# Transformer block with three-branch attention and a routed mixture-of-experts layer

A Trainium2 kernel in Tile, and a series of changes to it. Each change is traced through the code, then its result is given.

The kernel normalises and modulates 256 tokens, forms sliding, compressed and full attention branches, merges them through gates, and then sends the tokens through 32 experts in groups of four. Outside `overflow`, weights stream as chunks of up to 2048 columns from the sync queue into slots of the pool `keep`, handed out in turn by `chunk`; products that need more precision split an operand into a high and a low F32R tile. Matmuls write PSUM tiles handed out by `bank`, from one pool for the front part and a second pool for the experts, and the vector and scalar engines evacuate them. Tile generates the semaphores from the reads and writes of each tile, and `issue_after` adds ordering edges on one engine's queue. Each expert takes 64 token slots, and `overflow` handles experts that were chosen by more tokens.

## The inputs

The reference program's inputs, by name, type and shape:

~~~text
x: float32 [1, 256, 1024]
c: float32 [1, 1024]
w_ada: float32 [1, 1024, 6144]
b_ada: float32 [1, 6144]
g_mix: float32 [1, 1024]
g_ffn: float32 [1, 1024]
g_final: float32 [1024]
w_in: float32 [1, 1024, 4120]
cmp_pos: float32 [1, 2, 32, 64]
cmp_w1: float32 [1, 2, 2048, 256]
cmp_w2: float32 [1, 2, 256, 64]
sinks: float32 [1, 8]
rel_tab: float32 [32, 16]
w_branch: float32 [1, 2, 512, 1024]
w_out: float32 [1, 1024, 1024]
w_router: float32 [1, 1024, 32]
b_router: float32 [1, 32]
w_up: float32 [1, 32, 1024, 2048]
b_up: float32 [1, 32, 2048]
w_down: float32 [1, 32, 1024, 1024]
b_down: float32 [1, 32, 1024]
~~~

## The kernel

This version passes the check below. Parts that the changes do not touch are left out, as marked.

~~~python
import math
from contextlib import ExitStack, nullcontext
import numpy as np
import concourse.bass as bass
import concourse.tile as tile
from concourse import mybir
from concourse._compat import with_exitstack
F32 = mybir.dt.float32
F32R = mybir.dt.float32r
BF = mybir.dt.bfloat16
I32 = mybir.dt.int32
U32 = mybir.dt.uint32
AF = mybir.ActivationFunctionType
OP = mybir.AluOpType
PSUM = bass.MemoryType.PSUM
DRAM = bass.MemoryType.DRAM
S, D, E, H = 256, 1024, 32, 8
SL = 64
GRP = 4
MID = 16
SCALED = 8
NBASE = 9
NEG = -1e30
def _columns(*parts):
    d, o = {}, 0
    for n, w in parts:
        d[n] = (o, o + w)
        o += w
    return d, o
CP, CPW = _columns(("cond", 8), ("g_mix", 8), ("g_ffn", 8), ("b_router", 32), ("pos", 32), ("w_router", 256),
                   ("w2", 256), ("w_gate", 192), ("sinks", 8), ("b_ada", 48))
KC, KCW = _columns(("cmask", 32), ("bmask", 8), ("ident", 128), ("before", 128), ("slots", 64),
                   ("slot", 1), ("row", 1),
                   ("fold", 32))
def _bucket(n):
    n = np.maximum(n, 0)
    lr = np.log(np.maximum(n, 1).astype(np.float32) / np.float32(16)) / np.float32(math.log(8.0))
    large = 16 + (lr * np.float32(16)).astype(np.int32)
    return np.where(n < 16, n, np.minimum(large, 31))
# ... lines 40 to 42 left out
    def put(name, v):
        a, b = KC[name]
        k[:, a:b] = np.asarray(v, np.float32).reshape(128, b - a)
# ... lines 46 to 69 left out
    def pairs(a, b):
        return np.stack([a, b], axis=2).reshape(8, 128, 2048)
    def twos(a):
        return a.reshape(4, 2, 128, D).transpose(0, 2, 1, 3).reshape(4, 128, 2048)
    out["wada"] = c(np.concatenate([pairs(sc1, sh1), pairs(sc2, sh2), twos(ga1), twos(ga2)]))
    def quarters(a):
        return a.reshape(8, 128, 4, 256).transpose(2, 1, 0, 3).reshape(4, 128, 2048)
# ... lines 77 to 80 left out
    def heads(q):
        return q.reshape(D, 2, 4, 64).transpose(0, 2, 1, 3).reshape(D, 512)
# ... lines 83 to 103 left out
    def put(name, v):
        a, b = CP[name]
        cp[:, a:b] = v.reshape(128, b - a)
# ... lines 107 to 122 left out
_INS = ["x", "cpack", "kconst", "rel", "rows", "wada", "win1", "wks", "wing", "w1", "wbr", "wout",
        "wup", "wdn", "wlast"]
@with_exitstack
def tile_trunk(ctx: ExitStack, tc: tile.TileContext, A, out: bass.AP, dbg=None):
    nc = tc.nc
    V, ACT, PE, POOL = nc.vector, nc.scalar, nc.tensor, nc.gpsimd
    dbg = dbg or {}
    X = mybir.AxisListType.X
    keep = ctx.enter_context(tc.tile_pool(name="keep", bufs=1))
    dram = ctx.enter_context(tc.tile_pool(name="dram", bufs=1, space=DRAM))
    banks_of = [None, None]
    def bank(tag, shape):
        pool, tags = banks_of
        return pool.tile(shape, F32, name=tag, tag=tag, bufs=tags[tag])
    def fixed(shape, dt, name, tag=None):
        return keep.tile(shape, dt, name=name, tag=tag or name)
    BASE = [f"R{i}" for i in range(NBASE)]
    ALL = ["C"] + BASE + ["A", "F", "D", "H", "I", "G", "B", "E"]
# ... lines 141 to 143 left out
    def chunk(src, i, width=2048, slots=BASE, parts=1):
        n = order.setdefault(id(slots), [0])
        tag = slots[n[0] % len(slots)]
        if slots is ALL and n[0] == len(ALL) and once:
            tag = once.pop()
        else:
            n[0] += 1
        t = keep.tile([128, 2048], F32, name="chunk", tag=tag)
        for n in range(parts):
            cs = slice(n * width // parts, (n + 1) * width // parts)
            latest[0] = nc.sync.dma_start(t[:, cs], src[i][:, cs]).ins
        return t
# ... lines 156 to 171 left out
    def C(name):
        a, b = CP[name]
        return cp[:, a:b]
    def K(name):
        a, b = KC[name]
        return kc[:, a:b]
    ident = K("ident")
    def residual(i, q, slots):
        w = chunk(A["wada"], 16 + 4 * i + q, slots=slots).rearrange("p (b n) -> p b n", b=2)
        g = rg[:, i, 2 * q:2 * q + 2]
        for b in range(2):
            V.scalar_tensor_tensor(w[:, b], w[:, b], 1.0, condrow, op0=OP.mult, op1=OP.mult, accum_out=g[:, b:b + 1])
        V.tensor_tensor(g, g, C("b_ada")[:, 32 + 8 * i + 2 * q:34 + 8 * i + 2 * q], op=OP.add)
    def across(g, out, tag="pt"):
        for n in range(2):
            p = bank(tag, [128, 4, 128])
            for k in range(4):
                PE.transpose(p[:, k], g[:, 4 * n + k:4 * n + k + 1].to_broadcast([128, 128]), ident)
            ACT.copy(out[:, 512 * n:512 * n + 512], p.rearrange("p a b -> p (a b)"))
    def pow_half(pool, ss, name, tag=None):
        V.tensor_scalar(ss, ss, 1.0 / D, 1e-5, op0=OP.mult, op1=OP.add)
        r = pool.tile(ss.shape, F32, name=name, tag=tag or name)
        POOL.tensor_tensor(r, ss, half[:, 0:ss.shape[1]], op=OP.pow)
        return r
    with tc.tile_pool(name="front", bufs=1) as fr, tc.tile_pool(name="banks", bufs=1, space=PSUM) as ps:
        banks_of[:] = ps, {"z": 3, "two": 1, "pt": 2, "o": 1}
        def ptile():
            return bank("pt", [128, 512])
        parts = ["W0", "XT", "mTh", "E"]
        def split(src, n):
            tag = parts[0]
            parts.append(parts.pop(0))
            t = (fr if tag == "W0" else keep).tile([128, 2, 1024], F32R, name="hilo", tag=tag)
            hi, lo = t[:, 0], t[:, 1]
            ACT.copy(hi[:, 0:n], src)
            V.tensor_tensor(lo[:, 0:n], src, hi[:, 0:n].bitcast(F32), op=OP.subtract)
            return hi, lo
# ... lines 209 to 219 left out
        ss = fr.tile([128, 2], F32, name="ss1")
# ... lines 221 to 226 left out
        wrow = fr.tile([16, 384], F32, name="wrow", tag="PT", bufs=4)
        V.tensor_tensor(wrow, p[:16, :384], rel[0:16, 400:784], op=OP.add)
        wd = dram.tile([16, 384], F32, name="wd")
# ... lines 230 to 242 left out
        rrow = fr.tile([128, S], F32, name="rrow", tag="PT", bufs=4)
        ACT.copy(rrow, p)
        def norm(d2):
            V.tensor_tensor(xnT[:, 2 * d2:2 * d2 + 2], pts[d2].rearrange("p d a q -> p d (a q)"),
                            rrow[:, None, :].to_broadcast([128, 2, S]), op=OP.mult)
        def modulation(i, k, scale, shift, g):
            w = chunk(A["wada"], i * 8 + k).rearrange("p (b n) -> p b n", b=2)
            m = fr.tile([128, 2], F32, name="mod", bufs=2)
            for b in range(2):
                V.scalar_tensor_tensor(w[:, b], w[:, b], 1.0, condrow, op0=OP.mult, op1=OP.mult, accum_out=m[:, b:b + 1])
            V.tensor_scalar(scale[:, k:k + 1], m[:, 0:1], bada[:, 16 * i + k:16 * i + k + 1], g[:, k:k + 1],
                            op0=OP.add, op1=OP.mult)
            V.tensor_tensor(shift[:, k:k + 1], m[:, 1:2], bada[:, 16 * i + 8 + k:16 * i + 9 + k], op=OP.add)
        G1 = fr.tile([128, 8], F32, name="G1")
        sh1 = fr.tile([128, 8], F32, name="sh1")
# ... lines 258 to 262 left out
        def three(o, wh, wl, k, start, stop):
            PE.matmul(o, wh, hh[:, k], start=start, stop=False)
            PE.matmul(o, wl, hh[:, k], start=False, stop=False)
            PE.matmul(o, wh, hl[:, k], start=False, stop=stop)
        for k in range(8):
# ... lines 268 to 270 left out
            h = fr.tile([128, S], F32, name="h", tag="PT", bufs=4)
# ... lines 272 to 290 left out
        def hankel(j):
            t = fixed([128, 8, 256], F32, f"T{j}")
            with tc.issue_after(latest[0]):
                nc.sync.dma_start(t, bass.AP(tensor=wda.tensor, offset=wda.offset + j * 8 * 384,
                                             ap=[[1, 128], [384, 8], [1, 256]]))
            return t
        wks = chunk(A["wks"], 0, 1024)
        T = {1: hankel(1)}
        G = fixed([128, 2048], F32, "G")
# ... lines 300 to 305 left out
        def backwards(ap):
            return bass.AP(tensor=ap.tensor, offset=ap.offset + 127, ap=[list(z) for z in ap.ap[:-1]] + [[-1, 128]])
        def queries(t, z, m, eng):
            o = t.rearrange("p (a q) -> p a q", a=2)
            i = backwards(z[:, m].rearrange("p (a q) -> p a q", a=2))
            if eng:
                V.tensor_scalar(o, i, 0.125, None, op0=OP.mult)
            else:
                ACT.mul(o, i, 0.125)
# ... lines 315 to 321 left out
        bg = fr.tile([128, 2, 24], F32, name="bg")
# ... lines 323 to 330 left out
        pgs = fr.tile([128, 2, 128], F32, name="pgs", tag="PT", bufs=4)
# ... lines 332 to 339 left out
        for kv in range(2):
            kx = fr.tile([128, 2, S], F32, name="kx", tag="PT", bufs=4)
# ... lines 342 to 349 left out
            src = bass.AP(tensor=src.tensor, offset=src.offset,
                          ap=[list(src.ap[0]), [2, 16], [S, 2], [16, 15]])
            V.tensor_tensor(b[:, :, :, 0:15], src, pos[:, :, None, None].to_broadcast([128, 16, 2, 15]), op=OP.add)
            bl.append(b)
        oTh = fixed([128, 2, 4, S], F32R, "oTh", "A")
        oTl = fixed([128, 2, 4, S], F32R, "oTl", "F")
        nsink = fr.tile([128, 8], F32, name="nsink")
        V.tensor_scalar(nsink, C("sinks"), -1.0, None, op0=OP.mult)
        cmask = K("cmask").rearrange("p (a n) -> p a n", a=2)
        cneg = fr.tile([128, 2, 16], F32, name="cneg")
        V.tensor_scalar(cneg, cmask, -NEG, NEG, op0=OP.mult, op1=OP.add)
        def transposed(tiles, cols, eng):
            pt = bank("pt", [128, 4, 128])
            for i, t in enumerate(tiles):
                PE.transpose(pt[:, i, :], t[:, cols], ident)
            r = fr.tile([128, 4, 128], F32, name="PT", tag="PT", bufs=4)
            (V.tensor_copy if eng else ACT.copy)(r, pt)
            return r
        def put_o(br, qa, po):
            ACT.mul(oTh[:, br, :, qa], backwards(po), 0.5)
            V.scalar_tensor_tensor(oTl[:, br, :, qa], backwards(po), 0.5, oTh[:, br, :, qa].bitcast(F32), op0=OP.mult,
                                   op1=OP.subtract)
        wing = chunk(A["wing"], 0)
        def score(q, k, out):
            for g in range(2):
                PE.matmul(out(g), q(g), k(g), start=True, stop=True)
        def product(po, v, P, kc_, start, stop):
            pT = [transposed(P(g), slice(kc_ * 128, kc_ * 128 + 128), g) for g in range(2)]
            second = PE.matmul(po[64:128], v(1), pT[1], start=start, stop=stop).ins
            with tc.issue_after(second):
                PE.matmul(po[0:64], v(0), pT[0], start=start, stop=stop)
        def weights(a):
            n = 128 * (a + 1)
            j0 = 128 - 128 * a
            qa = slice(a * 128, a * 128 + 128)
            if a:
                Ps = [fixed([128, 4, 2, 256], F32, "P", "HI"[g]) for g in range(2)]
            else:
                P = fixed([128, 8, 2, 128], F32, "P", "E")
                Ps = [P[:, 4 * g:4 * g + 4] for g in range(2)]
            sm = fr.tile([128, 2, 8, 2], F32, name="sm", tag=f"sm{a}")
            for i in range(4):
                pS = bank("two", [128, 2, 2, 256])
                score(lambda g: qn[g * 64:g * 64 + 64, i, qa], lambda g: kk[g * 64:g * 64 + 64, :, 0:n],
                      lambda g: pS[:, g, :, 0:n])
                for g in range(2):
                    h = g * 4 + i
                    pr = Ps[g][:, i]
                    for br in range(2):
                        V.tensor_tensor_reduce(out=pr[:, br, 0:n], in0=pS[:, g, br, 0:n], in1=T[0][:, h, j0:256],
                                               scale=-1.0, scalar=3e38, op0=OP.add, op1=OP.min,
                                               accum_out=sm[:, 0, h, br:br + 1])
                        ACT.activation(pr[:, br, 0:n], pr[:, br, 0:n], AF.Exp, scale=-1.0,
                                       bias=sm[:, 0, h, br:br + 1], accum_out=sm[:, 1, h, br:br + 1])
            V.reciprocal(sm[:, 1], sm[:, 1])
            V.tensor_tensor(sm[:, 1], sm[:, 1], bg[:, a, 8:24].rearrange("p (b h) -> p h b", b=2), op=OP.mult)
            for br in range(2):
                for g in range(2):
                    for i in range(4):
                        V.tensor_scalar(Ps[g][:, i, br, 0:n], Ps[g][:, i, br, 0:n], sm[:, 1, g * 4 + i, br:br + 1],
                                        1.0, op0=OP.mult, op1=OP.mult)
            return Ps
        def values(a, po, Ps):
            for br in range(2):
                for kc_ in range(a + 1):
                    product(po, lambda g: vn[:, kc_, br * 128 + g * 64:br * 128 + g * 64 + 64],
                            lambda g: [Ps[g][:, i, br, :] for i in range(4)], kc_, br == 0 and kc_ == 0, False)
        def compressed(a, po):
            n = 128 * (a + 1)
            j0 = 128 - 128 * a
            qa = slice(a * 128, a * 128 + 128)
            pc = bank("two", [128, 4, 2, 16])
            for i in range(4):
                PE.matmul(pc[:, i], qn[:, i, qa], kb, start=True, stop=True)
            sc = fr.tile([128, 8, 16], F32, name="sc", tag="sc", bufs=2)
            cm = cmask[:, a, None, :].to_broadcast([128, 8, 16])
            V.tensor_tensor(sc, pc.rearrange("p i g n -> p (i g) n"), cneg[:, a, None, :].to_broadcast([128, 8, 16]),
                            op=OP.add)
            st = fr.tile([128, 2, 8], F32, name="st", bufs=2)
            V.tensor_reduce(st[:, 0], sc, X, OP.max)
            V.tensor_tensor(sc, sc, st[:, 0, :, None].to_broadcast([128, 8, 16]), op=OP.subtract)
            ACT.activation(sc, sc, AF.Exp)
            V.tensor_tensor(sc, sc, cm, op=OP.mult)
            V.tensor_reduce(st[:, 1], sc, X, OP.add)
            V.tensor_scalar(st[:, 1], st[:, 1], 1e-30, None, op0=OP.max)
            V.reciprocal(st[:, 1], st[:, 1])
            V.tensor_tensor(st[:, 1].rearrange("p (i g) -> p i g", i=4), st[:, 1].rearrange("p (i g) -> p i g", i=4),
                            bg[:, a, 0:8].rearrange("p (g i) -> p i g", g=2), op=OP.mult)
            V.tensor_tensor(sc, sc, st[:, 1, :, None].to_broadcast([128, 8, 16]), op=OP.mult)
            pt = bank("pt", [128, 128])
            PE.transpose(pt, sc.rearrange("p i n -> p (i n)"), ident)
            pcT = fr.tile([128, 128], F32, name="pcT", bufs=1)
            ACT.copy(pcT, pt)
            for i in range(4):
                PE.matmul(po[:, i, :], vb[:, i, :], pcT, start=False, stop=i == 3)
            put_o(0, qa, po)
        def sliding(a):
            n = 128 * (a + 1)
            j0 = 128 - 128 * a
            qa = slice(a * 128, a * 128 + 128)
            po = bank("o", [128, 4, 128])
            P = fixed([128, 8, n], F32, "Ps", "HI"[a])
            Ps = [P[:, 4 * g:4 * g + 4] for g in range(2)]
            sm = fr.tile([128, 3, 8], F32, name="sw", tag=f"sw{a}")
            for i in range(4):
                pS = bank("two", [128, 2, 2, 256])
                score(lambda g: qs[g * 64:g * 64 + 64, i, qa], lambda g: ks[g * 64:g * 64 + 64, 0:n],
                      lambda g: pS[:, g, 0, 0:n])
                for g in range(2):
                    h = g * 4 + i
                    pr = Ps[g][:, i, 0:n]
                    V.tensor_tensor_reduce(out=pr, in0=pS[:, g, 0, 0:n], in1=T[1][:, h, j0:256], scale=-1.0,
                                           scalar=nsink[:, h:h + 1], op0=OP.add, op1=OP.min,
                                           accum_out=sm[:, 0, h:h + 1])
                    ACT.activation(pr, pr, AF.Exp, scale=-1.0, bias=sm[:, 0, h:h + 1], accum_out=sm[:, 1, h:h + 1])
            V.tensor_tensor(sm[:, 2], sm[:, 0], C("sinks"), op=OP.add)
            ACT.activation(sm[:, 2], sm[:, 2], AF.Exp)
            V.tensor_tensor(sm[:, 1], sm[:, 1], sm[:, 2], op=OP.add)
            V.reciprocal(sm[:, 1], sm[:, 1])
            for g in range(2):
                for i in range(4):
                    V.tensor_scalar(Ps[g][:, i, 0:n], Ps[g][:, i, 0:n], sm[:, 1, g * 4 + i:g * 4 + i + 1], 1.0,
                                    op0=OP.mult, op1=OP.mult)
            for kc_ in range(a + 1):
                product(po, lambda g: vn[:, kc_, 256 + g * 64:256 + g * 64 + 64],
                        lambda g: [Ps[g][:, i] for i in range(4)], kc_, kc_ == 0, kc_ == a)
            put_o(1, qa, po)
        parts.remove("E")
        wh, wl = split(wks[:, 0:1024], 1024)
        p = bank("z", [128, S])
        for k in range(8):
            ms = slice(k * 128, k * 128 + 128)
            three(p, wh[:, ms], wl[:, ms], k, k == 0, k == 7)
        ACT.copy(ks, p)
        sliding(0)
        sliding(1)
        ph = bank("z", [128, 256])
        for hf in range(2):
            w1 = [chunk(A["w1"], 2 * hf + kv).rearrange("p (l n) -> p l n", l=8) for kv in range(2)]
            for l in range(8):
                lp = 8 * hf + l
# ... lines 491 to 494 left out
        hx = fr.tile([64, 256], F32, name="hx", tag="PT", bufs=4)
        hu = fr.tile([64, 256], F32, name="hu", tag="PT", bufs=4)
        ACT.copy(hx, ph[64:128])
        V.tensor_tensor(hx, ph[0:64], hx, op=OP.add)
        ACT.activation(hu, hx, AF.Square)
        V.tensor_scalar(hu, hu, 0.044715, 1.0, op0=OP.mult, op1=OP.add)
        V.tensor_tensor(hu, hu, hx, op=OP.mult)
        ACT.activation(hu, hu, AF.Tanh, scale=math.sqrt(2.0 / math.pi))
        V.scalar_tensor_tensor(hx, hu, 1.0, hx, op0=OP.add, op1=OP.mult)
        pt = bank("pt", [128, 2, 64])
        for b in range(2):
            PE.transpose(pt[:, b, :], hx[:, b * 128:(b + 1) * 128], ident[0:64, 0:64])
        hidk = fr.tile([128, 2, 32], F32, name="hidk")
        ACT.mul(hidk, pt[:, :, 0:32], 0.5)
        hidv = fr.tile([128, 2, 4, 32], F32, name="hidv", tag="PT", bufs=4)
        V.tensor_scalar(hidv, pt[:, :, None, 32:64].to_broadcast([128, 2, 4, 32]), 0.5, None, op0=OP.mult)
        w2 = C("w2").rearrange("p (v b n) -> p v b n", v=2, b=2)
        pk = bank("pt", [128, 64])
# ... lines 513 to 516 left out
        kb = fr.tile([128, 2, 16], F32, name="kb")
# ... lines 518 to 521 left out
        for b in range(2):
            PE.matmul(pv, hidv[:, b].rearrange("p i n -> p (i n)"), w2[:, 1, b, :], start=b == 0, stop=b == 1)
        V.tensor_tensor(vb, pv[:, None, :].to_broadcast([128, 8, 64]),
                        K("bmask")[:, :, None].to_broadcast([128, 8, 64]), op=OP.mult)
        vb = vb.rearrange("p (i g) d -> p i (g d)", i=4)
        T[0] = hankel(0)
        for a in range(2):
            po = bank("o", [128, 4, 128])
            values(a, po, weights(a))
            compressed(a, po)
        gm = [fixed([128, 2, 2, 512], F32, f"gm{i}", "DE"[i]) for i in range(2)]
        for q in range(4):
            pz = [bank("z", [128, 512]) for _ in range(2)]
            for c in range(2):
                w = (chunk(A["wing"], 2 * q + c) if q + c else wing).rearrange("p (f n) -> p f n", f=2)
                for f in range(2):
                    wh, wl = split(w[:, f], 1024)
                    for k2 in range(2):
                        k = 4 * c + 2 * f + k2
                        cs = slice(k2 * 512, k2 * 512 + 512)
                        for a in range(2):
                            ta = slice(a * 128, a * 128 + 128)
                            PE.matmul(pz[a], hh[:, k, ta], wh[:, cs], start=k == 0, stop=False)
                            PE.matmul(pz[a], hh[:, k, ta], wl[:, cs], start=False, stop=False)
                            PE.matmul(pz[a], hl[:, k, ta], wh[:, cs], start=False, stop=k == 7)
                if q > 1:
                    modulation(1, 2 * (q - 2) + c, G2, sh2, C("g_ffn"))
            for a in range(2):
                ACT.activation(gm[q // 2][:, q % 2, a], pz[a], AF.Tanh, scale=0.5)
        parts[:] = ["H", "I"] + [x for x in parts if x != "mTh"]
        mTh = fixed([128, 8, S], F32R, "mTh", "mTh")
        mTl = fixed([128, 8, S], F32R, "mTl", "B")
        g1b = fixed([128, D], F32, "g1b", "G")
        for h in range(2):
            t = gm[h]
            for b in range(2):
                pz = [bank(x, [128, 512]) for x in ("zz", "zo")[b]]
                w = chunk(A["wbr"], 2 * h + b).rearrange("p (f n) -> p f n", f=2)
                for f in range(2):
                    wh, wl = split(w[:, f], 1024)
                    for i2 in range(2):
                        i = 2 * f + i2
                        cs = slice(i2 * 512, i2 * 512 + 512)
                        for a in range(2):
                            ta = slice(a * 128, a * 128 + 128)
                            PE.matmul(pz[a], oTh[:, b, i, ta], wh[:, cs], start=i == 0, stop=False)
                            PE.matmul(pz[a], oTh[:, b, i, ta], wl[:, cs], start=False, stop=False)
                            PE.matmul(pz[a], oTl[:, b, i, ta], wh[:, cs], start=False, stop=i == 3)
                for a in range(2):
                    V.scalar_tensor_tensor(t[:, b, a], t[:, b, a], 1.0, pz[a], op0=OP.add, op1=OP.mult)
                residual(0, 2 * h + b, BASE)
                if h == 0:
                    modulation(1, 4 + b, G2, sh2, C("g_ffn"))
            for a in range(2):
                ta = slice(a * 128, a * 128 + 128)
                V.tensor_tensor(t[:, 0, a], t[:, 0, a], t[:, 1, a], op=OP.add)
                p = bank("pt", [128, 4, 128])
                for k in range(4):
                    PE.transpose(p[:, k], t[:, 0, a, k * 128:k * 128 + 128], ident)
                ACT.copy(mTh[:, 4 * h:4 * h + 4, ta], p)
                V.tensor_tensor(mTl[:, 4 * h:4 * h + 4, ta], p, mTh[:, 4 * h:4 * h + 4, ta].bitcast(F32),
                                op=OP.subtract)
        across(rg[:, 0], g1b)
        wr = C("w_router").rearrange("p (k n) -> p k n", k=8)
        rt = fixed([128, D], F32, "router", "qn")
        used = [0]
        def part(shape, dt=F32, size=4):
            n = math.prod(shape) * size // 4
            v = rt[:, used[0]:used[0] + n]
            used[0] += n
            if dt is not F32:
                v = v.bitcast(dt)
            dims = "abc"[:len(shape)]
            return v if len(shape) == 1 else v.rearrange(
                f"p ({' '.join(dims)}) -> p {' '.join(dims)}", **{d: k for d, k in zip(dims, shape)})
        wr2, lg, eq, e2, cv = part([8, E]), part([2, E]), part([2, 4, E]), part([2, 2, E]), part([E])
# ... lines 598 to 601 left out
        ss = fr.tile([128, 2, 4], F32, name="ss2")
# ... lines 603 to 605 left out
        s2 = fr.tile([128, 2], F32, name="s2")
        r2 = fixed([128, 2], F32, "r2")
        pl = bank("two", [128, S])
        for q in range(4):
# ... lines 610 to 624 left out
            if q == 2:
                ws = fr.tile([128, 8, E], F32, name="ws", tag="PT", bufs=4)
# ... lines 627 to 636 left out
            t = fr.tile([128, 2, 256], F32, name="t", tag="PT", bufs=4)
# ... lines 638 to 662 left out
        pls = fr.tile([128, S], F32, name="pls", tag="PT", bufs=4)
# ... lines 664 to 687 left out
    def swiglu(pool, gu):
        g2 = pool.tile([128, 256], F32, name="g2")
        V.tensor_scalar(g2, gu[:, 0:256], 7.0, 0.5, op0=OP.min, op1=OP.mult)
        t = pool.tile([128, 256], F32, name="th", bufs=2)
        ACT.activation(t, g2, AF.Tanh, scale=1.702)
        li = pool.tile([128, 256], F32, name="li")
        V.tensor_scalar(li, gu[:, 256:512], 7.0, -7.0, op0=OP.min, op1=OP.max)
        V.scalar_tensor_tensor(li, li, 1.0, g2, op0=OP.add, op1=OP.mult)
        V.scalar_tensor_tensor(t, t, 1.0, li, op0=OP.add, op1=OP.mult)
        return t
    g2b = fixed([128, D], F32, "g2b", "qn")
    with tc.tile_pool(name="moe", bufs=1) as mo, tc.tile_pool(name="banks2", bufs=1, space=PSUM) as ps:
# ... lines 700 to 702 left out
        def pair(name):
            return [bank(t, [128, 512]) for t in (("z", "z") if name == "gu" else ("z", "o"))]
        def norms(oh):
            n = oh.shape[2]
            p = bank("s", [128, n])
            for a in range(2):
                PE.matmul(p, r2[:, a:a + 1].to_broadcast([128, 128]), oh[:, a].bitcast(F32), start=a == 0, stop=a == 1)
            r = mo.tile([128, n], F32, name="rr")
            ACT.copy(r, p)
            return r
        ready = [None]
        def gather(g0, steps=None):
            oh = fixed([128, 2, GRP, SL], F32R, "oh")
            for a in range(2):
                last = V.tensor_tensor(oh[:, a], slots[:, None, :].to_broadcast([128, GRP, SL]),
                                       posm[:, a, g0:g0 + GRP, None].to_broadcast([128, GRP, SL]), op=OP.is_equal)
            XT = fixed([128, 8, GRP * SL], F32, "XT")
            rr = norms(oh.rearrange("p a e s -> p a (e s)"))
            def step(d2):
                ps_ = []
                for d in (2 * d2, 2 * d2 + 1):
                    p = bank(("pt", "s")[d % 2], [128, GRP * SL])
                    ps_.append(p)
                    ds_ = slice(d * 128, d * 128 + 128)
                    for j, (a, t) in enumerate(((0, xh), (1, xh), (0, xl), (1, xl))):
                        PE.matmul(p, t[:, a, ds_], oh[:, a].rearrange("p e s -> p (e s)"), start=j == 0, stop=j == 3)
                for d, p in zip((2 * d2, 2 * d2 + 1), ps_):
                    V.scalar_tensor_tensor(XT[:, d], p, G2[:, d:d + 1], rr, op0=OP.mult, op1=OP.mult)
                    ready[0] = ACT.activation(XT[:, d], XT[:, d], AF.Identity, bias=sh2[:, d:d + 1]).ins
            if steps is None:
                for d2 in range(4):
                    step(d2)
            else:
                steps.extend([step, last.ins])
            return XT
        def weigh():
            V.tensor_copy(count[:, 0:E], pp[0:1, 2])
            V.tensor_reduce(most, pp[0:1, 2], X, OP.max)
            V.tensor_copy(count[:, E:E + 1], most)
            for a in range(2):
                V.tensor_scalar(nm[:, a, 0:1], mx[:, a, 0:1], -1.0, None, op0=OP.mult)
                ACT.activation(gt[:, a], mx[:, a, 0:4], AF.Exp, bias=nm[:, a, 0:1], accum_out=nm[:, a, 1:2])
            V.reciprocal(nm[:, :, 1], nm[:, :, 1])
            V.tensor_tensor(gt, gt, nm[:, :, 1:2].to_broadcast([128, 2, 4]), op=OP.mult)
            for a in range(2):
                V.tensor_tensor(eq[:, a], eq[:, a], gt[:, a, :, None].to_broadcast([128, 4, E]), op=OP.mult)
                V.tensor_tensor(eq[:, a, 0:2], eq[:, a, 0:2], eq[:, a, 2:4], op=OP.add)
                V.tensor_tensor(gates[:, a], eq[:, a, 0], eq[:, a, 1], op=OP.add)
        def scatter_rows(e):
            p = bank("pt", [128, 2, 128])
            for a in range(2):
                PE.transpose(p[:, a], posm[:, a, e:e + 1].to_broadcast([128, 128]), ident)
            r = mo.tile([128, 2, 128], F32R, name="oht", tag="oht", bufs=2)
            V.tensor_scalar(r, p, slotc, None, op0=OP.is_equal)
            return r
        def up(e, XT, c0, step=lambda j: None):
            gu = pair("gu")
            ACT.copy(chosen[e % 2].rearrange("p (c n) -> p c n", c=2),
                     pick[:, 2 * e:2 * e + 2, None].to_broadcast([128, 2, 64]))
            for n in range(2):
                for j in range(4):
                    if n == 0:
                        step(j)
                    w = chunk(A["wup"], e * 8 + 4 * n + j, slots=ALL).rearrange("p (k c f) -> p k c f", k=2, c=2)
                    for k in range(2):
                        for c in range(2):
                            PE.matmul(gu[n][64 * c:64 * c + 64], XT[:, 2 * j + k, c0:c0 + 64], w[:, k, c],
                                      start=j == 0 and k == 0, stop=False)
                PE.matmul(gu[n], chosen[e % 2], bias[:, n * 512:(n + 1) * 512], start=False, stop=True)
            return gu
        both = fixed([128, D + 2 * E + 256], F32R, "bias", "xt")
        bias, pick = both[:, 0:D], both[:, D:D + 2 * E].bitcast(F32)
        chosen = [both[:, D + 2 * E + 128 * n:D + 2 * E + 128 * n + 128] for n in range(2)]
        def biases():
            ACT.copy(bias[0:64], rows[0:64])
            V.tensor_tensor(bias[64:128], rows[0:64], bias[0:64].bitcast(F32), op=OP.subtract)
            V.tensor_tensor(both[:, D:D + 2 * E], ident[:, 0:64], ident[:, 64:128], op=OP.add)
        def act(gu, n):
            h = mo.tile([128, 2, 128], F32, name="hTe", tag=f"hTe{n}")
            t = swiglu(mo, gu[n])
            p = bank("pt", [128, 2, 128])
            for b in range(2):
                PE.transpose(p[:, b], t[:, b * 128:(b + 1) * 128], ident)
            ACT.copy(h, p)
            return h
        def parts_of(po, scaled):
            hi = mo.tile([128, 2, 512], F32R, name="ohi", bufs=1)
            lo = mo.tile([128, 2, 512], F32R, name="olo", bufs=1)
            for n in range(2):
                o = po[n]
                if scaled:
                    o = mo.tile([128, 512], F32, name="og")
                    V.tensor_tensor(o, po[n], g2b[:, n * 512:(n + 1) * 512], op=OP.mult)
                ACT.copy(hi[:, n], o)
                V.tensor_tensor(lo[:, n], o, hi[:, n].bitcast(F32), op=OP.subtract)
            return hi, lo
        def down(e, gu):
            po = pair("po")
            for n1 in range(2):
                h = act(gu, n1)
                for b in range(2):
                    w = chunk(A["wdn"], e * 4 + 2 * n1 + b, slots=ALL).rearrange("p (c n) -> p c n", c=2)
                    for n in range(2):
                        for c in range(2):
                            PE.matmul(po[n][64 * c:64 * c + 64], h[:, b, 64 * c:64 * c + 64],
                                      w[:, c, n * 512:(n + 1) * 512], start=n1 == 0 and b == 0,
                                      stop=n1 == 1 and b == 1)
            return parts_of(po, e >= SCALED)
        def scale():
            for a in range(2):
                POOL.tensor_tensor(y[:, a], y[:, a], g2b, op=OP.mult)
                for part in (xh, xl):
                    POOL.tensor_tensor(y[:, a], y[:, a], part[:, a].bitcast(F32), op=OP.add)
        def combine(e, r, hi, lo):
            for a in range(2):
                for n in range(2):
                    p = bank("s", [128, 512])
                    PE.matmul(p, r[:, a], hi[:, n], start=True, stop=False)
                    PE.matmul(p, r[:, a], lo[:, n], start=False, stop=True)
                    ys = y[:, a, n * 512:(n + 1) * 512]
                    V.scalar_tensor_tensor(ys, p, gates[:, a, e:e + 1], ys, op0=OP.mult, op1=OP.add)
        def opening():
            y = fixed([128, 2, D], F32, "y", "mTh")
            gT = mo.tile([128, S], F32, name="gT", tag="oht", bufs=2)
            pt = bank("pt", [32, 2, 128])
            for a in range(2):
                PE.transpose(pt[:, a, :], gates[:, a], ident)
            ACT.copy(gT[96:128], pt.rearrange("p a b -> p (a b)"))
            for a in range(2):
                for n in range(2):
                    p = bank("s", [128, 512])
                    PE.matmul(p, gT[96:128, a * 128:(a + 1) * 128], rows[96:128, n * 512:(n + 1) * 512], start=True,
                              stop=True)
                    ACT.copy(y[:, a, n * 512:(n + 1) * 512], p)
            return y
        def overflow():
            most = nc.values_load(count[:, E:E + 1], min_val=0, max_val=S)
            with tc.If(most > SL, preferred_fallthrough_block=False):
                with tc.For_i(0, E, 1) as e:
                    own = nc.values_load(count[:, bass.ds(e, 1)], min_val=0, max_val=S)
                    with tc.If(own > SL):
                        pe = mo.tile([128, 2], F32, name="pe")
                        V.tensor_copy(pe, posm[:, :, bass.ds(e, 1)].rearrange("p a b -> p (a b)"))
                        ge = mo.tile([128, 2], F32, name="ge")
                        V.tensor_copy(ge, gates[:, :, bass.ds(e, 1)].rearrange("p a b -> p (a b)"))
                        for _ in range(S // SL - 1):
                            beyond(e, pe, ge)
        def beyond(e, pe, ge):
            V.tensor_scalar(pe, pe, -float(SL), None, op0=OP.add)
            bu = mo.tile([2, D], F32, name="bu", tag="ohi")
# ... lines 853 to 858 left out
            rt = mo.tile([128, 2, 128], F32R, name="ov_rt", tag="oht", bufs=2)
            V.tensor_scalar(rt, p, slotc, None, op0=OP.is_equal)
            XT = fixed([128, 8, SL], F32, "ov_XT", "XT")
            rr = norms(oh)
            def half_chunk(src, i, c):
                t = mo.tile([128, 1024], F32, name="ov_w", tag="olo")
                nc.scalar.dma_start(t, src[bass.ds(i, 1), :, c * 1024:c * 1024 + 1024].rearrange("o p n -> p (o n)"))
                return t
# ... lines 867 to 878 left out
            for n in range(2):
                for j in range(4):
                    for k in range(2):
                        w = half_chunk(A["wup"], e * 8 + 4 * n + j, k).rearrange("p (c f) -> p c f", c=2)
                        for c in range(2):
                            PE.matmul(gu[n][64 * c:64 * c + 64], XT[:, 2 * j + k], w[:, c], start=False,
                                      stop=j == 3 and k == 1)
            po = pair("po")
            for n1 in range(2):
                h = act(gu, n1)
                for b in range(2):
                    for c in range(2):
                        w = half_chunk(A["wdn"], e * 4 + 2 * n1 + b, c)
                        for n in range(2):
                            PE.matmul(po[n][64 * c:64 * c + 64], h[:, b, 64 * c:64 * c + 64],
                                      w[:, n * 512:(n + 1) * 512], start=n1 == 0 and b == 0,
                                      stop=n1 == 1 and b == 1)
            hi, lo = parts_of(po, True)
            for a in range(2):
                for n in range(2):
                    p = bank("s", [128, 512])
                    PE.matmul(p, rt[:, a], hi[:, n], start=True, stop=False)
                    PE.matmul(p, rt[:, a], lo[:, n], start=False, stop=True)
                    ys = y[:, a, n * 512:(n + 1) * 512]
                    V.scalar_tensor_tensor(ys, p, ge[:, a:a + 1], ys, op0=OP.mult, op1=OP.add)
        prev = None
        first = []
        XT = gather(0, first)
        with tc.issue_after(first[1]):
            biases()
            weigh()
        nXT = None
        for e in range(E):
            if e == MID:
                combine(*prev)
                prev = None
                overflow()
                XT = gather(e)
            gu = up(e, XT, (e % GRP) * SL, *(first[:1] if e == 0 else ()))
            if e == 1:
                y = opening()
            if prev is not None:
                combine(*prev)
            if e % GRP == GRP - 1 and e + 1 < E and e + 1 != MID:
                nXT = gather(e + 1)
            if e == SCALED:
                scale()
            r = scatter_rows(e)
            if e == E - 1:
                hT_ = [act(gu, n) for n in range(2)]
                continue
            hi, lo = down(e, gu)
            prev = (e, r, hi, lo)
            if e in (2, 3, 4, 5):
                residual(1, e - 2, ALL)
            if e == 6:
                across(rg[:, 1], g2b)
                gfb = fixed([128, D], F32, "gfb", "condrow")
                for n in range(2):
                    p = bank("s", [128, 512])
                    PE.matmul(p, K("row")[64:96, 0:1].to_broadcast([32, 128]), rows[64:96, n * 512:(n + 1) * 512],
                              start=True, stop=True)
                    ACT.copy(gfb[:, n * 512:(n + 1) * 512], p)
            if nXT is not None:
                XT, nXT = nXT, None
        last = fixed([128, 2, D], F32, "last", "XT")
        ss = mo.tile([128, 2, 4], F32, name="ss3", tag="rr")
        banks = pair("po") + pair("gu")
        for j in range(4):
# ... lines 948 to 954 left out
            t = mo.tile([128, 256], F32, name="t", tag="th", bufs=2)
            V.tensor_tensor(t, po, g2b[:, cs], op=OP.mult)
            p = bank("s", [128, 2, 256])
            if j < 3:
                hi = mo.tile([128, 256], F32R, name="ohi")
                lo = mo.tile([128, 256], F32R, name="olo")
# ... lines 961 to 969 left out
            for a in range(2):
                V.scalar_tensor_tensor(y[:, a, cs], p[a] if j == 3 else p[:, a], gates[:, a, E - 1:E], y[:, a, cs], op0=OP.mult, op1=OP.add)
                sq = mo.tile([128, 256], F32, name="sq", tag="li")
# ... lines 973 to 975 left out
        s3 = mo.tile([128, 2], F32, name="s3", tag="pe")
# ... lines 977 to 984 left out
def kernel(**inputs):
# ... lines 986 to 990 left out
    for name in _INS:
        arrays[f"in_{name}"] = lay[name]
        args[name] = nc.dram_tensor(f"in_{name}", lay[name].shape, mybir.dt.from_np(lay[name].dtype),
                                    kind="ExternalInput").ap()
    out = nc.dram_tensor("out_0", (S, D), F32, kind="ExternalOutput").ap()
# ... lines 996 to 1000 left out
~~~

## The check

Each version is built for the chip and then run in the instruction-level simulator with its race detector on. The run must end, and the outputs must be finite and agree with the reference within bounds. A version can fail by a data race (a PSUM bank conflict among them), a semaphore race, a deadlock, NaN or inf, wrong values, a read of memory that it has not written, or a refusal by the build. The simulator fills memory that was never written with NaN and refuses most reads of bytes that still belong to an earlier tile. Tile gives a tile its slot at its first write; tiles of one tag take their slots in the order in which the code first writes them, while other ready work may be reordered; a deadlock over slots is found when the kernel is built.

## Change 1, to the kernel above

~~~diff
--- before.py
+++ after.py
@@ -474,7 +474,6 @@
                 product(po, lambda g: vn[:, kc_, 256 + g * 64:256 + g * 64 + 64],
                         lambda g: [Ps[g][:, i] for i in range(4)], kc_, kc_ == 0, kc_ == a)
             put_o(1, qa, po)
-        parts.remove("E")
         wh, wl = split(wks[:, 0:1024], 1024)
         p = bank("z", [128, S])
         for k in range(8):
@@ -530,8 +529,41 @@
             values(a, po, weights(a))
             compressed(a, po)
         gm = [fixed([128, 2, 2, 512], F32, f"gm{i}", "DE"[i]) for i in range(2)]
+        def rows_chunk(z, i, r, k0, start, stop):
+            w = chunk(A["wada"], i).rearrange("p (j n) -> p j n", j=4)
+            for j in range(4):
+                PE.matmul(z[32 * j:32 * j + 32], cond[:, k0 + j * r // 4:k0 + j * r // 4 + 1].to_broadcast([128, 32]), w[:, j],
+                          start=start, stop=stop)
+        def second_modulation(z):
+            v = fr.tile([128, 512], F32, name="v", tag="PT", bufs=4)
+            ACT.copy(v, z)
+            p = bank("pt", [128, 4, 4])
+            for b in range(4):
+                PE.matmul(p[:, b], v[:, b * 128:b * 128 + 128],
+                          ident.rearrange("p (j r) -> p j r", j=4)[:, :, 0], start=True, stop=True)
+            p = p.rearrange("p b j -> p j b")
+            V.tensor_tensor(G2.rearrange("p (j b) -> p j b", j=2), p[:, 0:2],
+                            bada[:, 16:24].rearrange("p (j b) -> p j b", j=2), op=OP.add)
+            V.tensor_tensor(G2, G2, C("g_ffn"), op=OP.mult)
+            V.tensor_tensor(sh2.rearrange("p (j b) -> p j b", j=2), p[:, 2:4],
+                            bada[:, 24:32].rearrange("p (j b) -> p j b", j=2), op=OP.add)
+        def first_residual(z):
+            v = fr.tile([128, 512], F32, name="v", tag="PT", bufs=4)
+            nc.scalar.dma_start(v, A["arow"])
+            V.tensor_tensor(v, z, v, op=OP.add)
+            V.tensor_tensor(halves, ident[:, 0:64].rearrange("p (h r) -> p h r", h=2)[:, :, 0],
+                            ident[:, 64:128].rearrange("p (h r) -> p h r", h=2)[:, :, 0], op=OP.add)
+            for h in range(2):
+                p = bank("s", [128, 512])
+                PE.matmul(p, halves[:, h:h + 1].to_broadcast([128, 128]), v, start=True, stop=True)
+                ACT.copy(g1b[:, h * 512:h * 512 + 512], p)
+        halves = fr.tile([128, 2], F32, name="halves")
         for q in range(4):
             pz = [bank("z", [128, 512]) for _ in range(2)]
+            if q == 2:
+                parts.remove("E")
+            if q in (0, 2):
+                pm = bank("z", [128, 512])
             for c in range(2):
                 w = (chunk(A["wing"], 2 * q + c) if q + c else wing).rearrange("p (f n) -> p f n", f=2)
                 for f in range(2):
@@ -544,10 +576,16 @@
                             PE.matmul(pz[a], hh[:, k, ta], wh[:, cs], start=k == 0, stop=False)
                             PE.matmul(pz[a], hh[:, k, ta], wl[:, cs], start=False, stop=False)
                             PE.matmul(pz[a], hl[:, k, ta], wh[:, cs], start=False, stop=k == 7)
-                if q > 1:
-                    modulation(1, 2 * (q - 2) + c, G2, sh2, C("g_ffn"))
+                    if q < 2:
+                        k = 4 * q + 2 * c + f
+                        rows_chunk(pm, 8 + k, 1, k, k == 0, k == 7)
+                    elif q == 2:
+                        k = 2 * c + f
+                        rows_chunk(pm, 16 + k, 2, 2 * k, k == 0, k == 3)
             for a in range(2):
                 ACT.activation(gm[q // 2][:, q % 2, a], pz[a], AF.Tanh, scale=0.5)
+            if q == 1:
+                second_modulation(pm)
         parts[:] = ["H", "I"] + [x for x in parts if x != "mTh"]
         mTh = fixed([128, 8, S], F32R, "mTh", "mTh")
         mTl = fixed([128, 8, S], F32R, "mTl", "B")
~~~

The change computes the second modulation with matmuls in `rows_chunk` and `second_modulation`, defines `first_residual`, and keeps "E" in `parts` until `q == 2`. Two things are to be checked: whether the `hilo` tiles, `P` and `gm[1]` that take slot "E" each end before the next one's first write, and whether the `wada` chunks have the layout that `rows_chunk` contracts against `cond`.

"E" now stays in `parts` through `q` 0 and 1. `P` of `weights(0)` is last read in `values(0)`, ahead of this loop. Each `hilo` tile of the loop is last read by the 12 matmuls that follow its split. `gm[1]` takes "E" at its first write, the `AF.Tanh` that ends `q == 2`, after `parts.remove("E")`. The users of "E" end in turn.

The layout of `wada` shows in `modulation`: it multiplies `w[:, b]`, 128 by 1024, by `condrow`, and `accum_out` sums along the free dimension. A partition of chunk `8 + k` is therefore one output channel of block `k`, and the 1024 columns of each half are inputs. `rows_chunk` passes the same chunk as `rhs`, and a matmul computes `lhsT.T @ rhs`, which contracts the partitions. It sums over output channels, and `second_modulation` takes the input columns for outputs.

`G2` and `sh2` so hold products with the transposed matrices. `modulation(1, 4 + b, ...)` rewrites columns 4 and 5, but the calls for columns 0 to 3 are gone. `XT[:, 0:4]` is scaled and shifted wrongly, and the output leaves its bound.

Verdict: it gives wrong values.

Result: the version gave wrong values.

~~~text
output 0 (1, 256, 1024): relative error 5.616e-01 (under 2e-2 is asked for); farthest at (0, 236, 148): -2.2434122562408447 for 6.727721691131592
~~~

## Change 2, to the kernel above

~~~diff
--- before.py
+++ after.py
@@ -370,9 +370,15 @@
             V.scalar_tensor_tensor(oTl[:, br, :, qa], backwards(po), 0.5, oTh[:, br, :, qa].bitcast(F32), op0=OP.mult,
                                    op1=OP.subtract)
         wing = chunk(A["wing"], 0)
+        marks = [None] * 3
+        def behind(*engines):
+            st = ExitStack()
+            for n in engines:
+                st.enter_context(tc.issue_after(marks[n]))
+            return st
         def score(q, k, out):
             for g in range(2):
-                PE.matmul(out(g), q(g), k(g), start=True, stop=True)
+                marks[0] = PE.matmul(out(g), q(g), k(g), start=True, stop=True).ins
         def product(po, v, P, kc_, start, stop):
             pT = [transposed(P(g), slice(kc_ * 128, kc_ * 128 + 128), g) for g in range(2)]
             second = PE.matmul(po[64:128], v(1), pT[1], start=start, stop=stop).ins
@@ -396,11 +402,12 @@
                     h = g * 4 + i
                     pr = Ps[g][:, i]
                     for br in range(2):
-                        V.tensor_tensor_reduce(out=pr[:, br, 0:n], in0=pS[:, g, br, 0:n], in1=T[0][:, h, j0:256],
-                                               scale=-1.0, scalar=3e38, op0=OP.add, op1=OP.min,
-                                               accum_out=sm[:, 0, h, br:br + 1])
-                        ACT.activation(pr[:, br, 0:n], pr[:, br, 0:n], AF.Exp, scale=-1.0,
-                                       bias=sm[:, 0, h, br:br + 1], accum_out=sm[:, 1, h, br:br + 1])
+                        marks[1] = V.tensor_tensor_reduce(
+                            out=pr[:, br, 0:n], in0=pS[:, g, br, 0:n], in1=T[0][:, h, j0:256], scale=-1.0, scalar=3e38,
+                            op0=OP.add, op1=OP.min, accum_out=sm[:, 0, h, br:br + 1]).ins
+                        marks[2] = ACT.activation(
+                            pr[:, br, 0:n], pr[:, br, 0:n], AF.Exp, scale=-1.0, bias=sm[:, 0, h, br:br + 1],
+                            accum_out=sm[:, 1, h, br:br + 1]).ins
             V.reciprocal(sm[:, 1], sm[:, 1])
             V.tensor_tensor(sm[:, 1], sm[:, 1], bg[:, a, 8:24].rearrange("p (b h) -> p h b", b=2), op=OP.mult)
             for br in range(2):
@@ -530,7 +537,7 @@
             values(a, po, weights(a))
             compressed(a, po)
         gm = [fixed([128, 2, 2, 512], F32, f"gm{i}", "DE"[i]) for i in range(2)]
-        for q in range(4):
+        def merge_gates(q):
             pz = [bank("z", [128, 512]) for _ in range(2)]
             for c in range(2):
                 w = (chunk(A["wing"], 2 * q + c) if q + c else wing).rearrange("p (f n) -> p f n", f=2)
@@ -548,6 +555,9 @@
                     modulation(1, 2 * (q - 2) + c, G2, sh2, C("g_ffn"))
             for a in range(2):
                 ACT.activation(gm[q // 2][:, q % 2, a], pz[a], AF.Tanh, scale=0.5)
+        for q in range(4):
+            with behind(0, 1, 2) if q > 1 else nullcontext():
+                merge_gates(q)
         parts[:] = ["H", "I"] + [x for x in parts if x != "mTh"]
         mTh = fixed([128, 8, S], F32R, "mTh", "mTh")
         mTl = fixed([128, 8, S], F32R, "mTl", "B")
@@ -727,8 +737,9 @@
                     for j, (a, t) in enumerate(((0, xh), (1, xh), (0, xl), (1, xl))):
                         PE.matmul(p, t[:, a, ds_], oh[:, a].rearrange("p e s -> p (e s)"), start=j == 0, stop=j == 3)
                 for d, p in zip((2 * d2, 2 * d2 + 1), ps_):
-                    V.scalar_tensor_tensor(XT[:, d], p, G2[:, d:d + 1], rr, op0=OP.mult, op1=OP.mult)
-                    ready[0] = ACT.activation(XT[:, d], XT[:, d], AF.Identity, bias=sh2[:, d:d + 1]).ins
+                    done = V.scalar_tensor_tensor(XT[:, d], p, G2[:, d:d + 1], rr, op0=OP.mult, op1=OP.mult).ins
+                    ACT.activation(XT[:, d], XT[:, d], AF.Identity, bias=sh2[:, d:d + 1])
+                return done
             if steps is None:
                 for d2 in range(4):
                     step(d2)
@@ -736,9 +747,6 @@
                 steps.extend([step, last.ins])
             return XT
         def weigh():
-            V.tensor_copy(count[:, 0:E], pp[0:1, 2])
-            V.tensor_reduce(most, pp[0:1, 2], X, OP.max)
-            V.tensor_copy(count[:, E:E + 1], most)
             for a in range(2):
                 V.tensor_scalar(nm[:, a, 0:1], mx[:, a, 0:1], -1.0, None, op0=OP.mult)
                 ACT.activation(gt[:, a], mx[:, a, 0:4], AF.Exp, bias=nm[:, a, 0:1], accum_out=nm[:, a, 1:2])
@@ -774,9 +782,7 @@
         bias, pick = both[:, 0:D], both[:, D:D + 2 * E].bitcast(F32)
         chosen = [both[:, D + 2 * E + 128 * n:D + 2 * E + 128 * n + 128] for n in range(2)]
         def biases():
-            ACT.copy(bias[0:64], rows[0:64])
             V.tensor_tensor(bias[64:128], rows[0:64], bias[0:64].bitcast(F32), op=OP.subtract)
-            V.tensor_tensor(both[:, D:D + 2 * E], ident[:, 0:64], ident[:, 64:128], op=OP.add)
         def act(gu, n):
             h = mo.tile([128, 2, 128], F32, name="hTe", tag=f"hTe{n}")
             t = swiglu(mo, gu[n])
@@ -904,9 +910,18 @@
         prev = None
         first = []
         XT = gather(0, first)
+        ACT.copy(bias[0:64], rows[0:64])
         with tc.issue_after(first[1]):
-            biases()
-            weigh()
+            V.tensor_copy(count[:, 0:E], pp[0:1, 2])
+            V.tensor_reduce(most, pp[0:1, 2], X, OP.max)
+            V.tensor_copy(count[:, E:E + 1], most)
+            V.tensor_tensor(both[:, D:D + 2 * E], ident[:, 0:64], ident[:, 64:128], op=OP.add)
+        def opening_steps(j):
+            rows_ready = first[0](j)
+            if j == 1:
+                with tc.issue_after(rows_ready):
+                    biases()
+                    weigh()
         nXT = None
         for e in range(E):
             if e == MID:
@@ -914,7 +929,7 @@
                 prev = None
                 overflow()
                 XT = gather(e)
-            gu = up(e, XT, (e % GRP) * SL, *(first[:1] if e == 0 else ()))
+            gu = up(e, XT, (e % GRP) * SL, *((opening_steps,) if e == 0 else ()))
             if e == 1:
                 y = opening()
             if prev is not None:
~~~

The change queues `merge_gates` for `q > 1` behind instructions in `marks`, moves the `count`, `bias[0:64]` and `pick` writes out of `weigh` and `biases`, and defers the rest into `opening_steps` at `j == 1`. Two things are to be checked: whether the edges from `marks` form no cycle with slot releases, and whether `bias` and `gates` are written ahead of every reader with their sources still held.

After `weights(1)` the entries of `marks` hold its last score matmul, its last `tensor_tensor_reduce` and its last `AF.Exp`. These wait for `qn`, `kk`, `T[0]`, the one "two" slot and the `P` tiles in "H" and "I", all from earlier code. `merge_gates` takes "z", chunk, `hilo` and "mod" slots, "D" and "E", never "two", "H" or "I". Every edge runs forward, and the marked instructions wait for nothing held behind them.

The `pick` sum and `ACT.copy(bias[0:64], rows[0:64])` stand ahead of `up`, which opens by reading `pick`. `bias[64:128]` and `gates` are written at `j == 1`; outside `biases`, `bias` is first read by the matmul after all four `j`, and `gates` by later code at `e == 1`.

The reads of `pp` stay behind `first[1]`, ahead of every step. `eq` lies in `rt` under "qn", next written as `g2b` at `e == 6`; `rows` is read again in `opening`. No `mo` tile is first written between the old place of `weigh` and the new. `rows_ready` reads neither `bias` nor `gates`, so no circle closes.

Verdict: it passes the check.

Result: the version passed the check.

## Change 3, on top of change 2

~~~diff
--- before.py
+++ after.py
@@ -370,7 +370,7 @@
             V.scalar_tensor_tensor(oTl[:, br, :, qa], backwards(po), 0.5, oTh[:, br, :, qa].bitcast(F32), op0=OP.mult,
                                    op1=OP.subtract)
         wing = chunk(A["wing"], 0)
-        marks = [None] * 3
+        marks = [None] * 4
         def behind(*engines):
             st = ExitStack()
             for n in engines:
@@ -413,19 +413,17 @@
             for br in range(2):
                 for g in range(2):
                     for i in range(4):
-                        V.tensor_scalar(Ps[g][:, i, br, 0:n], Ps[g][:, i, br, 0:n], sm[:, 1, g * 4 + i, br:br + 1],
-                                        1.0, op0=OP.mult, op1=OP.mult)
+                        marks[3] = V.tensor_scalar(Ps[g][:, i, br, 0:n], Ps[g][:, i, br, 0:n],
+                                                   sm[:, 1, g * 4 + i, br:br + 1], 1.0, op0=OP.mult, op1=OP.mult).ins
             return Ps
         def values(a, po, Ps):
             for br in range(2):
                 for kc_ in range(a + 1):
                     product(po, lambda g: vn[:, kc_, br * 128 + g * 64:br * 128 + g * 64 + 64],
                             lambda g: [Ps[g][:, i, br, :] for i in range(4)], kc_, br == 0 and kc_ == 0, False)
-        def compressed(a, po):
-            n = 128 * (a + 1)
-            j0 = 128 - 128 * a
+        def compressed_weights(a):
             qa = slice(a * 128, a * 128 + 128)
-            pc = bank("two", [128, 4, 2, 16])
+            pc = bank("pt", [128, 4, 2, 16])
             for i in range(4):
                 PE.matmul(pc[:, i], qn[:, i, qa], kb, start=True, stop=True)
             sc = fr.tile([128, 8, 16], F32, name="sc", tag="sc", bufs=2)
@@ -443,6 +441,9 @@
             V.tensor_tensor(st[:, 1].rearrange("p (i g) -> p i g", i=4), st[:, 1].rearrange("p (i g) -> p i g", i=4),
                             bg[:, a, 0:8].rearrange("p (g i) -> p i g", g=2), op=OP.mult)
             V.tensor_tensor(sc, sc, st[:, 1, :, None].to_broadcast([128, 8, 16]), op=OP.mult)
+            return sc
+        def compressed(a, po, sc):
+            qa = slice(a * 128, a * 128 + 128)
             pt = bank("pt", [128, 128])
             PE.transpose(pt, sc.rearrange("p i n -> p (i n)"), ident)
             pcT = fr.tile([128, 128], F32, name="pcT", bufs=1)
@@ -532,10 +533,11 @@
                         K("bmask")[:, :, None].to_broadcast([128, 8, 64]), op=OP.mult)
         vb = vb.rearrange("p (i g) d -> p i (g d)", i=4)
         T[0] = hankel(0)
+        scs = [compressed_weights(a) for a in range(2)]
         for a in range(2):
             po = bank("o", [128, 4, 128])
             values(a, po, weights(a))
-            compressed(a, po)
+            compressed(a, po, scs[a])
         gm = [fixed([128, 2, 2, 512], F32, f"gm{i}", "DE"[i]) for i in range(2)]
         def merge_gates(q):
             pz = [bank("z", [128, 512]) for _ in range(2)]
@@ -552,7 +554,8 @@
                             PE.matmul(pz[a], hh[:, k, ta], wl[:, cs], start=False, stop=False)
                             PE.matmul(pz[a], hl[:, k, ta], wh[:, cs], start=False, stop=k == 7)
                 if q > 1:
-                    modulation(1, 2 * (q - 2) + c, G2, sh2, C("g_ffn"))
+                    with behind(3):
+                        modulation(1, 2 * (q - 2) + c, G2, sh2, C("g_ffn"))
             for a in range(2):
                 ACT.activation(gm[q // 2][:, q % 2, a], pz[a], AF.Tanh, scale=0.5)
         for q in range(4):
@@ -579,9 +582,10 @@
                             PE.matmul(pz[a], oTl[:, b, i, ta], wh[:, cs], start=False, stop=i == 3)
                 for a in range(2):
                     V.scalar_tensor_tensor(t[:, b, a], t[:, b, a], 1.0, pz[a], op0=OP.add, op1=OP.mult)
-                residual(0, 2 * h + b, BASE)
-                if h == 0:
-                    modulation(1, 4 + b, G2, sh2, C("g_ffn"))
+                with behind(3):
+                    residual(0, 2 * h + b, BASE)
+                    if h == 0:
+                        modulation(1, 4 + b, G2, sh2, C("g_ffn"))
             for a in range(2):
                 ta = slice(a * 128, a * 128 + 128)
                 V.tensor_tensor(t[:, 0, a], t[:, 0, a], t[:, 1, a], op=OP.add)
@@ -720,7 +724,6 @@
             r = mo.tile([128, n], F32, name="rr")
             ACT.copy(r, p)
             return r
-        ready = [None]
         def gather(g0, steps=None):
             oh = fixed([128, 2, GRP, SL], F32R, "oh")
             for a in range(2):
~~~

The change splits `compressed_weights` out of `compressed`, runs it for both halves before `values`, moves `pc` to "pt", queues the loops' `modulation` and `residual` calls behind `marks[3]`, and drops `ready`. Two things are to be checked: whether both `sc` tiles keep their slots until `compressed` transposes them, and whether the `behind(3)` edges form no cycle with the slots those vector instructions hold or await.

`sc` has the tag "sc" with `bufs=2`, and `compressed_weights` runs twice, so each half has its own slot. The last reader of each is `PE.transpose` in `compressed(a, po, scs[a])`, and these calls open no third `sc`. `pc` is 128 fp32 columns, 512 bytes, inside one "pt" bank, and the first `V.tensor_tensor` is its only reader. Its four matmuls have `start=True` in that bank; the Trainium skill's PSUM page says this clears bits and not data, and none of the four accumulates. Both tiles therefore hold their weights until the transpose.

`marks[3]` ends as the last `V.tensor_scalar` of `weights(1)`. It needs `Ps` in "H" and "I", `sm1`, and through the scores the "two" slot. The edge binds only vector instructions, so a `wada` chunk may load early and hold its `R` slot until its multiply runs.

`weights(1)` takes no `R` slot and no "mod" slot, and reads neither `G2` nor `rg`. The held chunks delay only later code, and no wait returns to `marks[3]`. `ready` has no remaining use, since `step` returns `done`.

Verdict: it passes the check.

Result: the version passed the check.
